# A change to a kernel

A Trainium2 kernel in raw Bass. Each change is traced through the code before it is run; then its result is given, and at the end why.

## The inputs

From the reference program:

~~~python
D_MODEL = 1024
BATCH = 1
SEQ = 512
DEPTH = 2
GRID_W = 64
CTX_LEN = 256
POOL_WINDOWS = (2, 4, 8, 16)
POOL_GROUPS = len(POOL_WINDOWS)
POOL_DIM = D_MODEL // 4
POOL_GROUP_DIM = POOL_DIM // POOL_GROUPS
HG_HEADS = 4
HG_DK = 128
HG_DV = (D_MODEL // 4) // HG_HEADS
HG_QK = HG_HEADS * HG_DK
HG_V = HG_HEADS * HG_DV
HG_CHUNK = 64
MLA_HEADS = 8
MLA_NOPE = 64
MLA_ROPE = 32
MLA_V = (D_MODEL // 2) // MLA_HEADS
MLA_Q_LORA = D_MODEL // 4
MLA_KV_LORA = D_MODEL // 8
MLA_QK = MLA_NOPE + MLA_ROPE
MLA_SCALE = MLA_QK ** -0.5
ROPE_BASE = 10000.0
Q_BLOCK = 128
MIX_DIM = POOL_DIM + HG_V + MLA_HEADS * MLA_V
COL_WIDTHS = (POOL_DIM, HG_QK, HG_QK, HG_QK, HG_V, HG_V, MLA_Q_LORA, MLA_KV_LORA, MLA_ROPE)
IN_DIM = sum(COL_WIDTHS)
COL_SPLITS = tuple(int(s) for s in np.cumsum(COL_WIDTHS)[:-1])
N_GROUPS = 4
EXPERTS_PER_GROUP = 8
N_EXPERTS = N_GROUPS * EXPERTS_PER_GROUP
TOP_K = 2
D_EXPERT = D_MODEL // 2
MOE_BLOCK = 128
ALPHA = (2 * DEPTH) ** 0.25
EPS = 1e-6
~~~

The reference program's inputs, by name, type and shape:

~~~text
x: float32 [1, 512, 1024]
c: float32 [1, 1024]
ctx: float32 [1, 256, 1024]
c_ctx: float32 [1024]
w_mod: float32 [2, 1024, 6144]
b_mod: float32 [2, 6144]
w_in: float32 [2, 1024, 2720]
pool_w: float32 [2, 4, 64, 64]
pool_scale: float32 [2, 256]
hg_lb_logits: float32 [2, 2, 512]
hg_norm_g: float32 [2, 256]
mla_q_norm_g: float32 [2, 256]
mla_w_uq: float32 [2, 256, 768]
mla_kv_norm_g: float32 [2, 128]
mla_w_ukv: float32 [2, 128, 1024]
w_out: float32 [2, 1024, 1024]
ln1_g: float32 [2, 1024]
ln1_b: float32 [2, 1024]
ln2_g: float32 [2, 1024]
ln2_b: float32 [2, 1024]
router_group_w: float32 [2, 1024, 4]
router_group_b: float32 [2, 4]
router_expert_w: float32 [2, 1024, 32]
router_expert_b: float32 [2, 32]
expert_w1: float32 [2, 32, 1024, 512]
expert_w3: float32 [2, 32, 1024, 512]
expert_w2: float32 [2, 32, 512, 1024]
~~~

## The kernel

This version passes the check below. Parts that the changes do not touch are left out, as marked.

~~~python
from contextlib import ExitStack
import numpy as np
import concourse.bass as bass
from concourse import mybir
F32 = mybir.dt.float32
U8 = mybir.dt.uint8
U32 = mybir.dt.uint32
I32 = mybir.dt.int32
ALU = mybir.AluOpType
ACT = mybir.ActivationFunctionType
AX = mybir.AxisListType
P = 128
D = 1024
DC = D // P
SEQ, CTX, DEPTH = 512, 256, 2
LT, CT = SEQ // P, CTX // P
NT = LT + CT
# ... lines 18 to 29 left out
MAXB = 44
SURE_BLOCKS = 2 * LT
ROWS_PER_LAYER = (NT, LT)
# ... lines 33 to 35 left out
SH1, SC1, G1, SH2, SC2, G2 = range(6)
# ... lines 37 to 81 left out
    def tick(self, key=None, by=1):
        self.count += by
        self.book[self.name, key] = self.count
        return self.sem, by
    def at(self, key=None):
        return self.sem, self.book.get((self.name, key), 1)
# ... lines 88 to 103 left out
class Kernel:
    def __init__(self, nc, io, book, ctx):
        self.nc, self.io, self.book = nc, io, book
        sb = lambda name, n, dt=F32: ctx.enter_context(nc.sbuf_tensor(name, [P, n], dt))
        self.x = sb("x", NT * D)[:, :].rearrange("p (t d) -> p t d", t=NT)
        self.feat = sb("feat", DC * NT * P)
        self.w = sb("w", 24576)
        self.tok = sb("tok", NT * TOKW)
        self.scr = sb("scr", 6144)
# ... lines 113 to 119 stand in the diff
        self.small = sb("small", 160)
        self.logits = sb("logits", NT * 36)
        self.gates = sb("gates", 2 * NT)
        self.routei = sb("routei", 256, U32)
        self.psum = ctx.enter_context(nc.psum_tensor("psum", [P, 4096], F32))
        self.h_dram = [nc.dram_tensor(f"h_rows{l}", (ROWS_PER_LAYER[l] * P, D), F32, kind="Internal").ap() for l in range(DEPTH)]
        self.y_dram = nc.dram_tensor("y_rows", (MAXB * P, D), F32, kind="Internal").ap()
        self.row_dram = [nc.dram_tensor(f"row_token{l}", (MAXB * P, 1), U32, kind="Internal").ap() for l in range(DEPTH)]
# ... lines 128 to 130 left out
    def sig(self, name, kind=Signal):
        if name not in self.signals:
            self.signals[name] = kind(self.ctx.enter_context(self.nc.semaphore(name)), name, self.book)
        return self.signals[name]
    def c(self, name):
        o, n = CONST[name]
        return self.const[:, o:o + n]
    def open_slot(self, pe, key):
        n = len(self.slots)
        self.slots.append(key)
        self.book["slot", key] = n % 4
        if n >= 4:
            self.wait_read(pe, self.slots[n - 4])
        return self.slot(key)
    def wait_read(self, pe, key):
        for who in ("psum_read_by_scalar", "psum_read_by_vector"):
            if (who, key) in self.book:
                pe.wait_ge(*self.sig(who).at(key))
    def slot(self, key):
        s = self.book.get(("slot", key), 0)
        return self.psum[:, s * 1024:(s + 1) * 1024]
    def full(self, key):
        return self.sig("psum_full").at(key)
    def ring(self, n, cols=512):
        return self.w[:, (n % 2) * 4096:(n % 2) * 4096 + DC * cols].rearrange("p (c n) -> p c n", c=DC)
# ... lines 156 to 163 left out
    def tokv(self, a, b):
        return self.tok[:, :].rearrange("p (t n) -> p t n", t=NT)[:, :, a:b]
    def row(self, n):
        return self.scr[:, n * D:(n + 1) * D] if n < 6 else self.tok[:, (n - 6) * D:(n - 5) * D]
# ... lines 168 to 170 left out
    def poolw(self):
        return self.w[0:64, 23680:23936]
    def router_w(self):
        return self.tok[:, 6144:6432].rearrange("p (c n) -> p c n", c=DC)
    def router_b(self):
# ... lines 176 to 181 stand in the diff
MOD_ROWS = ((R_G1L, G1, 0), (R_G1C, G1, 1), (R_SC2L, SC2, 0), (R_SH2L, SH2, 0), (R_SC2C, SC2, 1), (R_SH2C, SH2, 1),
            (R_G2L, G2, 0), (R_G2C, G2, 1))
# ... lines 184 to 189 stand in the diff
        return ("mod", l, n)
    if n < RING_OUT:
        s = n - RING_IN
        if s < 3:
            return ("proj", l, s, 3)
        return ("proj", l, s, (ROWS_PER_LAYER[l] if s == 3 else NT) - 1)
    return ("out", l, ROWS_PER_LAYER[l] - 1)
def sync_program(k, sp):
    io, nc = k.io, k.nc
    first = k.sig("first_loads")
    sp.dma_start(k.const[:, :], io["shape_const"]).then_inc(*first.tick("const", 16))
    for s, name in enumerate(("c", "c_ctx")):
        src = io[name] if s else io[name][0, :]
        sp.dma_start(k.cvec[:, :].rearrange("p (c s) -> p c s", s=2)[:, :, s], src.rearrange("(c p) -> p c", p=P),
                     allow_slow_non_contiguous=True).then_inc(*first.tick("c", 16))
    sp.dma_start(k.scr[:, 3072:3072 + 2 * len(LEVELS) * P], io["shape_masks"]).then_inc(*first.tick("masks", 16))
# ... lines 206 to 215 stand in the diff
            src, (a, w) = io["w_in"][l], IN_SLICES[n - RING_IN]
        else:
            src, a, w = io["w_out"][l], 512 * (n - RING_OUT), 512
# ... lines 219 to 230 stand in the diff
        for n in range(RING_IN + 2, RING_OUT):
            load_ring(l, n)
        sp.wait_ge(*k.full(("pool", l, 3)))
        mla_w = k.sig("mla_weights_loaded")
# ... lines 235 to 240 stand in the diff
        sp.wait_ge(*k.sig("psum_read_by_scalar").at(("mixed", l, ROWS_PER_LAYER[l] - 1)))
        for r, name in ((R_LN1G, "ln1_g"), (R_LN1B, "ln1_b"), (R_LN2G, "ln2_g"), (R_LN2B, "ln2_b")):
            sp.dma_start(k.row(r), io[name][l].partition_broadcast(P)).then_inc(*rows.tick(l, 16))
        for name, n, o in (("router_group_w", NG, 0), ("router_expert_w", NE, NG)):
            sp.dma_start(k.router_w()[:, :, o:o + n], io[name][l].rearrange("(c p) n -> p c n", p=P)).then_inc(*rows.tick(l, 16))
        for name, n, o in (("router_group_b", NG, 0), ("router_expert_b", NE, NG)):
            sp.dma_start(k.router_b()[:, o:o + n], io[name][l].partition_broadcast(P)).then_inc(*rows.tick(l, 16))
        for t in range(ROWS_PER_LAYER[l]):
            sp.wait_ge(*k.sig("h2_ready").at((l, t)))
            sp.dma_start(k.h_dram[l][t * P:(t + 1) * P, :], k.w[:, 20480 + (t % 2) * D:20480 + (t % 2 + 1) * D]) \
              .then_inc(*k.sig("h2_stored%d" % (t % 2)).tick((l, t), 16))
        moe_sync(k, sp, l)
    for s in ("out_stored",):
        sp.wait_ge(*k.sig(s).at("all"))
def matmuls(pe, out, pairs):
    for n, (a, b) in enumerate(pairs):
        ins = pe.matmul(out, a, b, start=(n == 0), stop=(n == len(pairs) - 1))
    return ins
def tensor_program(k, pe):
    full = k.sig("psum_full")
    ident = k.c("ident")
    ring_in = [k.sig("ring0_loaded"), k.sig("ring1_loaded")]
# ... lines 263 to 276 stand in the diff
            z = k.scr[:, (t % 2) * D:(t % 2 + 1) * D]
            for c in range(DC):
                ins = pe.transpose(ps[:, c * P:(c + 1) * P], z[:, c * P:(c + 1) * P], ident)
            ins.then_inc(*full.tick(("h", l, t)))
        for s in range(3):
            n = RING_IN + s
            pe.wait_ge(*ring_in[n % 2].at((l, n)))
            w = k.ring(n)
            cuts = ((0, 512), (512, 768)) if s or T == NT else ((0, 512),)
            for hd in range(HEADS_G):
                ps = k.open_slot(pe, ("proj", l, s, hd))
# ... lines 288 to 292 left out
        for s in range(3, 6):
            n = RING_IN + s
            pe.wait_ge(*ring_in[n % 2].at((l, n)))
# ... lines 296 to 316 left out
        pooled = k.feat[0:64, 3072:6144].rearrange("p (g t) -> p g t", g=4)
        for j in range(2):
            ps = k.open_slot(pe, ("poolout", l, j))
# ... lines 320 to 322 left out
            for g in (2 * j, 2 * j + 1):
                for a, b in ((0, 512), (512, 768))[:1 + (T == NT)]:
                    ins = matmuls(pe, ps[64 * (g % 2):64 * (g % 2) + 64, a:b], [(k.poolw()[:, 64 * g:64 * g + 64], pooled[:, g, a:b])])
# ... lines 326 to 332 stand in the diff
                ins = pe.matmul(ps[:, c * P:(c + 1) * P], m[:, v * DC + c, s:s + 1].to_broadcast([P, P]), ident, start=True, stop=True)
            ins.then_inc(*full.tick(("row", l, r)))
        for n in (RING_OUT, RING_OUT + 1):
            pe.wait_ge(*ring_in[n % 2].at((l, n)))
        for n in range(T + 1):
            if n < T:
                ps = k.open_slot(pe, ("out", l, n))
                if n == 0:
                    k.wait_read(pe, ("mixed", l, T - 1))
                for half in range(2):
                    w = k.ring(RING_OUT + half)
                    ins = matmuls(pe, ps[:, half * 512:half * 512 + 512],
                                  [(k.feat_c(c, n * P, (n + 1) * P), w[:, c, :]) for c in range(DC)])
                ins.then_inc(*full.tick(("out", l, n)))
            if n:
# ... lines 348 to 351 left out
                for c in range(DC):
                    ins = pe.transpose(ps[:, c * P:(c + 1) * P], z[:, c * P:(c + 1) * P], ident)
                ins.then_inc(*full.tick(("h2", l, t)))
                ps = k.open_slot(pe, ("logit", l, t))
                k.wait_read(pe, ("h2", l, t))
                h2t = k.w[:, 22528 + (t % 2) * D:22528 + (t % 2 + 1) * D].rearrange("p (c t) -> p c t", c=DC)
                rw = k.router_w()
                ins = matmuls(pe, ps[:, 0:36], [(h2t[:, c, :], rw[:, c, :]) for c in range(DC)])
                ins.then_inc(*full.tick(("logit", l, t)))
        ps = k.open_slot(pe, ("rank", l))
        pe.wait_ge(*k.sig("choices_ready").at(l))
        ch = k.choices(2)
        for t in range(T):
            ins = matmuls(pe, ps[:, t * 32:t * 32 + 32], [(k.c("ones"), ch[:, s, :]) for s in range(t)] + [(k.c("before"), ch[:, t, :])])
# ... lines 366 to 371 stand in the diff
        a, b = {4: (0, 256), 5: (256, 416)}[s]
# ... lines 373 to 383 stand in the diff
        for dr in range(2):
            ps = k.open_slot(pe, ("keys", l, hd, dr))
            pe.wait_ge(*k.sig("decayed").at((l, hd, dr)))
            for c in range(NT):
                ins = pe.transpose(ps[:, c * P:(c + 1) * P], dring(hd * 18 + dr)[:, c, :], ident)
            ins.then_inc(*full.tick(("keys", l, hd, dr)))
            ps = k.open_slot(pe, ("adds", l, hd, dr))
# ... lines 391 to 394 left out
        ps = k.open_slot(pe, ("diag", l, hd))
# ... lines 396 to 398 left out
        for m in range(2 * len(LEVELS)):
            ps = k.open_slot(pe, ("level", l, hd, m))
            pe.wait_ge(*k.sig("decayed").at((l, hd, 4 + m)))
            dz = dring(hd * 18 + 4 + m)
# ... lines 403 to 408 stand in the diff
        for c in range(T):
            terms = [(at[:, c, :], v[:, c, 64 * hd:64 * hd + 64])]
            for dr in range(2):
                n = TURNS[dr].index(c)
# ... lines 413 to 418 stand in the diff
            pe.wait_ge(*k.sig("readout_ready").at(l))
        for j in range(2):
            ins = pe.transpose(ps[:, j * P:(j + 1) * P], k.tokv(C_P, C_P + 256)[:, t, j * P:(j + 1) * P], ident)
        ins.then_inc(*full.tick(("readout", l, t)))
def tensor_attention(k, pe, l):
    full, ident, T = k.sig("psum_full"), k.c("ident"), ROWS_PER_LAYER[l]
# ... lines 425 to 428 left out
    for t in range(NT):
        ps = k.open_slot(pe, ("latent", l, t))
# ... lines 431 to 435 left out
        pe.transpose(ps[:, 2 * P:3 * P], ckv[:, t, :], ident).then_inc(*full.tick(("latent", l, t)))
# ... lines 437 to 447 left out
        ps = k.open_slot(pe, ("kv", l, t))
# ... lines 449 to 490 left out
        ps = k.open_slot(pe, ("mixed", l, t))
# ... lines 492 to 504 left out
def scalar_program(k, act):
    nc = k.nc
    step = k.sig("scalar_step")
    read = k.sig("psum_read_by_scalar")
# ... lines 509 to 512 left out
    def rstd(key, out, log, src, scale=1.0):
# ... lines 514 to 516 left out
    act.wait_ge(*k.sig("first_loads").at("masks"))
    act.activation(k.small[:, 0:16], k.cvec[:, :], ACT.Exp, scale=-1.0).then_inc(*k.sig("c_exp").tick())
    act.wait_ge(*k.sig("bound_gap").at())
# ... lines 520 to 528 stand in the diff
            s = 0 if t < LT else 1
            act.wait_ge(*k.full(("h", l, t)))
            ps = k.slot(("h", l, t))
            for c in range(4):
                ins = act.activation(k.feat_c(c, t * P, (t + 1) * P), ps[:, c * P:(c + 1) * P], ACT.Identity,
                                     scale=m[:, SC1 * DC + c, s:s + 1], bias=m[:, SH1 * DC + c, s:s + 1])
            ins.then_inc(*read.tick(("h", l, t)))
        tmp = lambda n, w: k.scr[:, n * 768:n * 768 + w]
        for s in range(3):
            w = tcols if s == 0 else NT * P
            for hd in range(HEADS_G):
                key = ("proj", l, s, hd)
                if s == 0:
                    act.wait_ge(*k.full(key))
                    if hd:
                        act.wait_ge(*k.sig("psum_read_by_vector").at(("proj", l, s, hd - 1)))
                    act.activation(tmp(0, w), k.slot(key)[:, 0:w], ACT.Exp, scale=-1.0).then_inc(*k.sig("q_exp").tick((l, hd)))
                else:
                    act.wait_ge(*k.sig("psum_read_by_vector").at(key))
# ... lines 548 to 550 left out
        act.wait_ge(*k.sig("y_cleared").at())
        for s, o in ((3, C_P), (4, C_V), (5, C_CQ)):
            for t in range(T if s == 3 else NT):
# ... lines 554 to 556 left out
                act.copy(k.tokv(o + a, o + b)[:, t, :], k.slot(key)[:, a:b]).then_inc(*read.tick(key))
        pooled = k.feat[0:64, 3072:6144].rearrange("p (g t) -> p g t", g=4)
        for g in range(4):
            act.wait_ge(*k.full(("pool", l, g)))
            act.copy(pooled[:, g, 0:tcols], k.slot(("pool", l, g))[0:64, 0:tcols]).then_inc(*read.tick(("pool", l, g)))
# ... lines 562 to 579 left out
        for r, _, _ in MOD_ROWS:
            act.wait_ge(*k.full(("row", l, r)))
            act.copy(k.row(r), k.slot(("row", l, r))).then_inc(*read.tick(("row", l, r)))
# ... lines 583 to 590 left out
        act.activation(k.feat[:, 672:672 + 4 * T], k.feat[:, 672:672 + 4 * T], ACT.Exp).then_inc(*k.sig("group_exp").tick(l))
        act.wait_ge(*k.sig("second_minus_first").at(l))
        act.activation(k.feat[:, 1160:1160 + T], k.feat[:, 1160:1160 + T], ACT.Exp).then_inc(*k.sig("second_exp").tick(l))
        moe_scalar(k, act, l)
# ... lines 595 to 600 stand in the diff
        act.wait_ge(*k.full(("logit", l, t - 2)))
    act.copy(k.w[:, 22528 + (t % 2) * D:22528 + (t % 2 + 1) * D], k.slot(("h2", l, t))).then_inc(*read.tick(("h2", l, t)))
def decay_end(k, l, n):
    hd, m = divmod(n, 18)
    if m < 2:
        return k.full(("keys", l, hd, m))
    if m < 4:
        return k.sig("decayed").at((l, hd, m))
    return k.full(("level", l, hd, m - 4))
# ... lines 610 to 616 stand in the diff
    for dr, x in enumerate((xf, xb)):
        ins = act.activation(k.small[:, SM_END + 24 * dr:SM_END + 24 * dr + 24].rearrange("p (h c) -> p h c", h=HEADS_G), x[:, :, :, P], ACT.Exp)
    ins.then_inc(*k.sig("ends_ready").tick(l))
    def exp(hd, m):
        n = hd * 18 + m
# ... lines 622 to 629 stand in the diff
            src = d[:, 0:c, :]
        act.activation(d[:, 0:c, :], src, ACT.Exp).then_inc(*k.sig("decay_ready").tick((l, hd, m)))
    def keys(hd, dr):
# ... lines 633 to 635 left out
        act.copy(kt, k.slot(("keys", l, hd, dr))[:, 0:768]).then_inc(*read.tick(("keys", l, hd, dr)))
    for hd in range(HEADS_G):
# ... lines 638 to 640 left out
        keys(hd, 0)
        exp(hd, 3)
# ... lines 643 to 648 stand in the diff
def scalar_attention(k, act, l, rstd):
    T = ROWS_PER_LAYER[l]
    read = k.sig("psum_read_by_scalar")
# ... lines 652 to 656 left out
        key = ("latent", l, t)
# ... lines 658 to 662 left out
    for t in range(NT):
# ... lines 664 to 670 left out
        key = ("kv", l, t)
# ... lines 672 to 678 left out
        key = ("kT", l, t)
        act.wait_ge(*k.full(key))
        act.copy(k.mla(1)[:, :, t * P:(t + 1) * P], k.slot(key)[0:QK, :].rearrange("p (h t) -> p h t", h=HEADS_A)).then_inc(*read.tick(key))
# ... lines 682 to 701 left out
        key = ("mixed", l, t)
# ... lines 703 to 705 left out
def vector_program(k, dve):
    step = k.sig("vector_step")
    read = k.sig("psum_read_by_vector")
# ... lines 709 to 723 left out
    link(dve.tensor_scalar(e, e, 1.0, None, ALU.add))
    link(dve.reciprocal(e, e))
    dve.tensor_tensor(k.cvec[:, :], k.cvec[:, :], e, ALU.mult).then_inc(*k.sig("c_ready").tick())
    dve.wait_ge(*k.sig("first_loads").at("masks"))
    link(dve.tensor_copy(k.masks[:, :], k.scr[:, 3072:3072 + 2 * len(LEVELS) * P]))
    dve.wait_ge(*k.sig("x_loaded").at())
    dve.tensor_copy(k.routei[:, 240:240 + NT], k.c("token"))
# ... lines 731 to 737 stand in the diff
        if l:
            dve.wait_ge(*k.sig("moe_done").at(l - 1))
        for dr in range(2):
# ... lines 741 to 756 stand in the diff
                if t >= 2:
                    dve.wait_ge(*k.full(("h", l, t - 2)))
                dve.wait_ge(*k.sig("rstd_ready").at(("h", l, NT - 1)))
                dve.tensor_scalar(k.scr[:, (t % 2) * D:(t % 2 + 1) * D], k.x[:, t, :], mv(k)[:, t, 0:1],
                                  k.stats[:, ST_RSTD + t:ST_RSTD + t + 1], ALU.subtract, ALU.mult).then_inc(*k.sig("z_ready").tick((l, t)))
            if t:
# ... lines 763 to 766 left out
                for c in range(4, 8):
                    ins = dve.tensor_scalar(k.feat_c(c, u * P, (u + 1) * P), ps[:, c * P:(c + 1) * P],
                                            m[:, SC1 * DC + c, s:s + 1], m[:, SH1 * DC + c, s:s + 1], ALU.mult, ALU.add)
                ins.then_inc(*read.tick(("h", l, u)))
        tmp = lambda n, w: k.scr[:, n * 768:n * 768 + w]
        for s in range(3):
            w = tcols if s == 0 else NT * P
            for hd in range(HEADS_G):
# ... lines 775 to 785 left out
                dve.tensor_scalar(tmp(1, w), ps, -Z_MIN, 0.0, ALU.add, ALU.min).then_inc(*read.tick(key))
# ... lines 787 to 802 left out
        dve.wait_ge(*k.sig("psum_read_by_scalar").at(("hgout", l, HEADS_G - 1)))
        link(dve.tensor_tensor(sq, o, o, ALU.mult))
        dve.tensor_reduce(k.small[:, SM_SS:SM_SS + n], k.scr[:, 0:T * 256].rearrange("p (n e) -> p n e", e=DV_G), AX.X, ALU.add) \
           .then_inc(*k.sig("variance_ready").tick(("hg", l)))
        dve.wait_ge(*k.sig("gate_exp").at(l))
        link(dve.tensor_scalar(gs, gs, 1.0, None, ALU.add))
        link(dve.reciprocal(gs, gs))
        link(dve.tensor_tensor(gs, gs, g, ALU.mult))
        dve.wait_ge(*k.sig("rstd_ready").at(("hg", l)))
# ... lines 812 to 817 stand in the diff
        moe_vector(k, dve, l)
        for t in range(T):
            xa, xb = (k.feat[:, n * D:(n + 1) * D] for n in (2 * (t % 2), 2 * (t % 2) + 1))
            dve.wait_ge(*k.sig("y_gathered%d" % (t % 2)).at((l, t)))
            link(dve.tensor_scalar(xb, xb, k.gates[:, NT + t:NT + t + 1], None, ALU.mult))
            link(dve.scalar_tensor_tensor(xa, xa, k.gates[:, t:t + 1], xb, ALU.mult, ALU.add))
            link(dve.tensor_tensor(xa, xa, k.row(R_G2L if t < LT else R_G2C), ALU.mult))
            dve.scalar_tensor_tensor(k.x[:, t, :], k.x[:, t, :], ALPHA, xa, ALU.mult, ALU.add).then_inc(*k.sig("y_used").tick((l, t)))
            dve.wait_ge(*k.sig("y_used").at((l, t)))
            statistics(("post2", l, t), t)
            link(normalise(k.x[:, t, :], ("post2", l, t), t))
# ... lines 829 to 834 stand in the diff
        lg = k.logits[:, 0:16].rearrange("p (l n) -> p l n", l=DEPTH)
        mx, e0, e1, p0 = (k.logits[:, 16 + 8 * n:24 + 8 * n] for n in range(4))
# ... lines 837 to 840 left out
        link(dve.tensor_tensor(mx, e0, e1, ALU.add))
# ... lines 842 to 844 left out
        link(dve.tensor_tensor(e1, p0, e1, ALU.add))
# ... lines 846 to 848 left out
    dve.tensor_scalar(c[:, K_OML:K_OML + 8], c[:, K_LB:K_LB + 8], -1.0, 1.0, ALU.mult, ALU.add)
    link(dve.tensor_scalar(c[:, K_IND:K_IND + 8], c[:, K_LB:K_LB + 8], 0.0, None, ALU.is_equal))
def halves(ap, h):
    return ap.rearrange("p c (b t) -> p c b t", t=2 * h)
# ... lines 853 to 862 stand in the diff
    decayed = k.sig("decayed")
    dve.wait_ge(*k.sig("ends_ready").at(l))
    for hd in range(HEADS_G):
        q, kf, kb = (a[:, hd] for a in arrays)
        for m, (src, out) in enumerate(((kf, None), (kb, None), (q, qd[:, 0]), (q, qd[:, 1]))):
            d = dring(hd * 18 + m)
# ... lines 869 to 873 left out
        for dr in range(2):
            key = ("adds", l, hd, dr)
            dve.wait_ge(*k.full(key))
            for n in range(NT - 1):
                c = TURNS[dr][n]
                add = k.slot(key)[:, c * 64:(c + 1) * 64]
# ... lines 880 to 886 left out
        key = ("diag", l, hd)
        dve.wait_ge(*k.full(key))
        dve.tensor_copy(at[:, 0:T, :], k.slot(key)[:, 0:T * P].rearrange("p (c t) -> p c t", c=T)).then_inc(*read.tick(key))
        for m in range(2 * len(LEVELS) + 1):
            if m < 2 * len(LEVELS):
                h, dr = LEVELS[m // 2], m % 2
                d = halves(dring(hd * 18 + 4 + m)[:, 0:T, :], h)
# ... lines 894 to 898 left out
            if m:
                key = ("level", l, hd, m - 1)
                dve.wait_ge(*k.full(key))
# ... lines 902 to 907 stand in the diff
    small = k.small
    dve.wait_ge(*k.sig("readout_ready").at(l))
    for o, w, n, key in ((C_CQ, 256, T, "cq"), (C_CKV, 128, NT, "ckv")):
# ... lines 911 to 914 left out
        dve.tensor_reduce(small[:, s:s + n], sq, AX.X, ALU.add).then_inc(*k.sig("variance_ready").tick((key, l)))
    for o, w, n, key in ((C_CQ, 256, T, "cq"), (C_CKV, 128, NT, "ckv")):
# ... lines 917 to 919 left out
        ins = dve.tensor_tensor(v, v, small[:, r:r + n].unsqueeze(2).to_broadcast([P, n, w]), ALU.mult)
# ... lines 921 to 934 left out
    for t in range(NT):
        if t < T:
            if t < LT:
                dve.wait_ge(*k.sig("psum_read_by_scalar").at(("q", l, t)))
# ... lines 939 to 944 left out
        dve.tensor_copy(kt[:, :, NOPE:QK], kr.to_broadcast([P, HEADS_A, ROPE])).then_inc(*k.sig("k_roped").tick((l, t)))
# ... lines 946 to 950 left out
    for n in range(len(turns) + 1):
        if n < len(turns):
# ... lines 953 to 957 left out
            if n >= 4:
                dve.wait_ge(*k.sig("psum_read_by_scalar").at(("score", l) + turns[n - 4]))
# ... lines 960 to 962 left out
        if n:
# ... lines 964 to 966 left out
            dve.wait_ge(*k.sig("psum_read_by_scalar").at(("score", l, hd, t)))
            if n >= 5:
                dve.wait_ge(*k.sig("psum_read_by_scalar").at(("pv", l) + turns[n - 5]))
# ... lines 970 to 976 left out
def vector_post_mixer(k, dve, l, link, statistics, normalise):
    T = ROWS_PER_LAYER[l]
    read = k.sig("psum_read_by_vector")
    dve.wait_ge(*k.sig("norm_rows_loaded").at(l))
    dve.wait_ge(*k.sig("psum_read_by_scalar").at(("row", l, R_G2C)))
    def logits(t):
        key = ("logit", l, t)
        dve.wait_ge(*k.full(key))
        dve.tensor_tensor(k.logits[:, 36 * t:36 * t + 36], k.slot(key)[:, 0:36], k.router_b(), ALU.add).then_inc(*read.tick(key))
    for t in range(T):
        ctx = t >= LT
        z = k.w[:, 20480 + (t % 2) * D:20480 + (t % 2 + 1) * D]
        key = ("out", l, t)
# ... lines 990 to 1004 left out
        dve.tensor_tensor(z, z, k.row(R_SH2C if ctx else R_SH2L), ALU.add).then_inc(*k.sig("h2_ready").tick((l, t)))
# ... lines 1006 to 1010 left out
def vector_route(k, dve, l, link):
    T = ROWS_PER_LAYER[l]
    read = k.sig("psum_read_by_vector")
# ... lines 1014 to 1024 left out
    place, prod = (f[:, o:o + 192].rearrange("p (t e) -> p t e", t=NT)[:, 0:T, :] for o in (1280, 1472))
# ... lines 1026 to 1032 left out
        ins = dve.max(gm[:, t, :], gl[:, t, :])
    link(ins)
    dve.tensor_tensor(eg, lg[:, :, 0:NG], gm[:, :, 0:1].to_broadcast([P, T, NG]), ALU.subtract).then_inc(*k.sig("group_logits_ready").tick(l))
    for t in range(T):
        ins = dve.max_index(gi[:, t, :], gm[:, t, :], gl[:, t, :])
# ... lines 1038 to 1045 left out
        ins = dve.max(ev[:, t, :], le[:, t, :])
# ... lines 1047 to 1049 left out
        ins = dve.max_index(ei[:, t, :], ev[:, t, :], le[:, t, :])
# ... lines 1051 to 1053 left out
        ins = dve.tensor_tensor(k.choices(j)[:, 0:T, :], iota.unsqueeze(1).to_broadcast([P, T, NE]), ef[:, :, j:j + 1].to_broadcast([P, T, NE]), ALU.is_equal)
    link(ins)
    dve.tensor_tensor(k.choices(2)[:, 0:T, :], k.choices(0)[:, 0:T, :], k.choices(1)[:, 0:T, :], ALU.add).then_inc(*k.sig("choices_ready").tick(l))
# ... lines 1057 to 1063 left out
    key = ("rank", l)
# ... lines 1065 to 1072 left out
    dve.tensor_tensor(place, rank, base.unsqueeze(1).to_broadcast([P, T, NE]), ALU.add).then_inc(*read.tick(key))
# ... lines 1074 to 1077 left out
        ins = dve.tensor_copy(ri[:, RI_SLOT + NT * j:RI_SLOT + NT * j + T], rows[:, NT * j:NT * j + T])
# ... lines 1079 to 1082 left out
    link(dve.tensor_reduce(by, cmp, AX.X, ALU.add))
    link(dve.tensor_scalar(by, by, float(NE - 1), None, ALU.min))
    dve.tensor_copy(ri[:, RI_TABLE:RI_TABLE + MAXB], by)
    link(dve.tensor_scalar(tn, k.c("pairs"), pend[:, NE - 1:NE], None, ALU.is_lt))
    link(dve.tensor_reduce(tc, tn, AX.X, ALU.add))
    dve.tensor_copy(ri[:, RI_TURNS:RI_TURNS + 1], tc).then_inc(*k.sig("table_ready").tick(l))
    dve.wait_ge(*k.sig("table_ready").at(l))
def pool_program(k, pool):
    io = k.io
    step = k.sig("pool_step")
    cols_in = k.sig("columns_loaded")
    def link(ins):
        ins.then_inc(*step.tick())
        pool.wait_ge(*step.last())
    def col(dst, src):
        pool.dma_start(dst, src, allow_slow_non_contiguous=True)
    for l in range(DEPTH):
        c = lambda o, n: k.cols[:, 32 * l + o:32 * l + o + n]
        for dst, src in ((k.bmod[:, 48 * l:48 * l + 48], io["b_mod"][l].rearrange("(j p) -> p j", p=P)),
                         (c(K_PS, 2), io["pool_scale"][l].rearrange("(j p) -> p j", p=P)),
                         (c(K_HN, 2), io["hg_norm_g"][l].rearrange("(j p) -> p j", p=P)),
                         (c(K_QN, 2), io["mla_q_norm_g"][l].rearrange("(j p) -> p j", p=P)),
                         (c(K_KN, 1), io["mla_kv_norm_g"][l].rearrange("(j p) -> p j", p=P)),
                         (k.logits[:, 8 * l:8 * l + 8], io["hg_lb_logits"][l].rearrange("r (h p) -> p (r h)", p=P))):
            pool.dma_start(dst, src, allow_slow_non_contiguous=True).then_inc(*cols_in.tick(0, 16))
# ... lines 1108 to 1133 stand in the diff
                elif m == 3:
                    ins = pool.tensor_tensor(d[:, 0:T, :], xb[:, 0:T, P:P + 1].to_broadcast([P, T, P]), xb[:, 0:T, 0:P], ALU.subtract)
                else:
# ... lines 1137 to 1140 left out
                    mid = mid.to_broadcast([P, T, P // (2 * h), h])
# ... lines 1142 to 1173 left out
def moe_sync(k, sp, l):
    io = k.io
# ... lines 1176 to 1178 left out
    sp.wait_ge(*k.sig("table_ready").at(l))
    sp.wait_ge(*k.full(("rank", l)))
    for p in range(2):
        sp.wait_ge(*k.sig("h2_stored%d" % p).at((l, T - 2 + (T + p) % 2)))
        sp.sem_inc(gu[p].sem, gu[p].per())
        sp.sem_inc(dn[p].sem, dn[p].per())
    turns = block_turns(k, sp, l)
    with sp.Fori(0, turns) as i:
        for p in range(2):
            e = sp.value_load(k.routei[0:1, bass.ds(i * 2 + (RI_TABLE + p), 1)], min_val=0, max_val=NE - 1)
            sp.wait_ge(*pe.before(("gate_up", p), i))
            for which, name in ((0, "expert_w1"), (1, "expert_w3")):
                sp.dma_start(wbuf(k, p, which), io[name][l, bass.ds(e, 1)].rearrange("e (p c) n -> p (e c n)", p=P)).then_inc(*gu[p].tick(None, 16))
            sp.wait_ge(*pe.before(("down", p), i))
            sp.dma_start(wbuf(k, p, 2), io["expert_w2"][l, bass.ds(e, 1)].rearrange("e (p c) n -> p (e c n)", p=P)).then_inc(*dn[p].tick(None, 16))
    for s in gu + dn:
        s.close()
    if l == DEPTH - 1:
        for t in range(LT):
            sp.wait_ge(*k.sig("x_ready").at((l, t)))
            sp.dma_start(io["out"][0, t * P:(t + 1) * P, :], k.x[:, t, :]).then_inc(*k.sig("out_stored").tick("all", 16))
# ... lines 1200 to 1230 left out
def moe_tensor(k, pe, l):
    ident = k.c("ident")
    sig, act, dve = (lsig(k, n, l) for n in ("moe_tensor", "moe_scalar", "moe_vector"))
    gu, dn = ([lsig(k, "%s_loaded%d_" % (n, p), l) for p in range(2)] for n in ("gate_up", "down"))
    xin = [lsig(k, "rows_gathered%d_" % p, l) for p in range(2)]
    slot = lambda n: k.psum[:, n * 1024:(n + 1) * 1024]
    for key in k.slots[-4:]:
# ... lines 1238 to 1278 left out
def moe_scalar(k, act, l):
    sig, pe, dve = (lsig(k, n, l) for n in ("moe_scalar", "moe_tensor", "moe_vector"))
    stored = [lsig(k, "y_stored%d_" % p, l) for p in range(2)]
    slot = lambda n: k.psum[:, n * 1024:(n + 1) * 1024]
# ... lines 1283 to 1287 left out
    with act.Fori(0, turns) as i:
        for p in range(2):
            act.wait_ge(*pe.now(("x", p), i))
            act.wait_ge(*pe.before(("gate_up", p), i))
            act.copy(k.feat[:, X_T[p]:X_T[p] + D], slot(0)).then_inc(*sig.tick(("x_t", p)))
# ... lines 1293 to 1295 left out
        for p in range(2):
            act.wait_ge(*pe.now(("down", p), i))
            act.wait_ge(*stored[p].before(None, i))
            act.copy(k.feat[:, Y_ROWS[p]:Y_ROWS[p] + 512], slot(3)[:, 0:512]).then_inc(*sig.tick(("y", p)))
            act.wait_ge(*sig.now(("y", p), i))
            act.wait_ge(*dve.now(("y", p), i))
            act.dma_start(k.y_dram.rearrange("(b p) d -> p b d", p=P)[:, bass.ds(i * 2 + p, 1), :],
                          k.feat[:, Y_ROWS[p]:Y_ROWS[p] + D].unsqueeze(1)).then_inc(*stored[p].tick(None, 16))
    for s in [sig] + stored:
        s.close()
def moe_vector(k, dve, l):
    sig, pe, act = (lsig(k, n, l) for n in ("moe_vector", "moe_tensor", "moe_scalar"))
    stored = [lsig(k, "y_stored%d_" % p, l) for p in range(2)]
    slot = lambda n: k.psum[:, n * 1024:(n + 1) * 1024]
    dve.sem_inc(sig.sem, sig.per())
    turns = block_turns(k, dve, l)
    with dve.Fori(0, turns) as i:
        for p in range(2):
            g, u = slot(1 + p)[:, 0:DE], slot(1 + p)[:, 512:512 + DE]
            e, h = k.scr[:, GATE_EXP[p]:GATE_EXP[p] + DE], k.scr[:, HID[p]:HID[p] + DE]
            def silu():
                dve.wait_ge(*act.now(("exp", p), i))
                dve.tensor_scalar(e, e, 1.0, None, ALU.add).then_inc(*sig.tick(("one", p)))
# ... lines 1319 to 1333 left out
def y_copy(k, dve, sig, pe, stored, slot, p, i):
    dve.wait_ge(*pe.now(("down", p), i))
    dve.wait_ge(*stored[p].before(None, i))
    dve.tensor_copy(k.feat[:, Y_ROWS[p] + 512:Y_ROWS[p] + D], slot(3)[:, 512:1024]).then_inc(*sig.tick(("y", p)))
# ... lines 1338 to 1360 left out
def kernel(**inputs):
# ... lines 1362 to 1367 left out
    for _ in range(2):
        nc = bacc.Bacc("TRN2", target_bir_lowering=False, num_devices=1)
        io = {n.removeprefix("in_"): nc.dram_tensor(n, a.shape, mybir.dt.from_np(a.dtype), kind="ExternalInput").ap()
              for n, a in arrays.items()}
        io["out"] = nc.dram_tensor("out", (1, SEQ, D), F32, kind="ExternalOutput").ap()
# ... lines 1373 to 1375 left out
~~~

## The check

Each version is built for the chip and then run in the instruction-level simulator with its race detector on. The run must end, and the outputs must be finite and agree with the reference within bounds. A version can fail by a data race, a semaphore race, a deadlock, NaN or inf, wrong values, a read of memory that it has not written, or a refusal by the build. The simulator fills memory that was never written with NaN and refuses most reads of bytes that still belong to an earlier tile.

## Change 1, to the kernel above

~~~diff
--- before.py
+++ after.py
@@ -113,7 +113,7 @@
         self.const = sb("const", CONSTW)
         self.masks = sb("masks", 2 * len(LEVELS) * P, U8)
         self.cvec = sb("cvec", DC * 2)
-        self.modc = sb("modc", 48 * 2)
+        self.modc = sb("modc", 48 * 2 * DEPTH)
         self.bmod = sb("bmod", 48 * DEPTH)
         self.cols = sb("cols", 32 * DEPTH)
         self.stats = sb("stats", 64)
@@ -176,6 +176,10 @@
         return self.tok[:, 6432:6468]
     def choices(self, n):
         return self.feat[:, n * 192:(n + 1) * 192].rearrange("p (t e) -> p t e", t=NT)
+    def mod(self, l):
+        return self.modc[:, 96 * l:96 * l + 96].rearrange("p (j s) -> p j s", s=2)
+    def mod_row(self, n):
+        return self.scr[0:2, 5632:6144] if n % 2 else self.feat[0:2, 2304:2816]
     def latent(self):
         return self.w[:, 20480:22784].rearrange("p (c t) -> p c t", c=3)
 R_G1L, R_LN1G, R_LN1B, R_G1C, R_SC2L, R_SH2L, R_SC2C, R_SH2C, R_G2L, R_G2C, R_LN2G, R_LN2B = range(12)
@@ -184,6 +188,13 @@
 K_PS, K_HN, K_QN, K_KN, K_LB, K_OML, K_IND = 0, 2, 4, 6, 8, 16, 24
 TURNS = ((4, 5, 0, 1, 2, 3), (5, 4, 3, 2, 1, 0))
 RING_MOD, RING_IN, RING_OUT, RING_N = 0, 12, 18, 20
+RING_ORDER = [(0, n) for n in range(RING_IN)]
+for _l in range(DEPTH):
+    RING_ORDER += [(_l, n) for n in range(RING_IN, RING_OUT)]
+    RING_ORDER += [(_l + 1, n) for n in range(RING_IN) if _l + 1 < DEPTH]
+    RING_ORDER += [(_l, n) for n in range(RING_OUT, RING_N)]
+MOD_LEVELS = (2, 7, 12)
+RING_D = 4
 IN_SLICES = ((I_Q, 512), (I_ZF, 512), (I_ZB, 512), (I_P, 256), (I_V, 512), (I_CQ, 416))
 def last_reader(l, n):
     if n < RING_IN:
@@ -206,10 +217,11 @@
     ring_in = [k.sig("ring0_loaded"), k.sig("ring1_loaded")]
     x_in = k.sig("x_loaded")
     def load_ring(l, n):
-        if n >= 2:
-            sp.wait_ge(*k.full(last_reader(l, n - 2)))
-        elif l:
+        place = RING_ORDER.index((l, n))
+        if l and n in (RING_IN, RING_IN + 1):
             sp.wait_ge(*k.sig("moe_done").at(l - 1))
+        elif place >= 2:
+            sp.wait_ge(*k.full(last_reader(*RING_ORDER[place - 2])))
         if n < RING_IN:
             src, a, w = io["w_mod"][l], 512 * n, 512
         elif n < RING_OUT:
@@ -219,12 +231,14 @@
         sp.dma_start(k.ring(n, w), src.rearrange("(c p) n -> p c n", p=P)[:, :, a:a + w]) \
           .then_inc(*ring_in[n % 2].tick((l, n), 16))
     for l in range(DEPTH):
-        for n in range(2):
-            load_ring(l, n)
         if l == 0:
+            for n in range(2):
+                load_ring(l, n)
             sp.dma_start(k.x[:, 0:LT, :], io["x"][0].rearrange("(t p) d -> p t d", p=P)).then_inc(*x_in.tick(None, 16))
             sp.dma_start(k.x[:, LT:NT, :], io["ctx"][0].rearrange("(t p) d -> p t d", p=P)).then_inc(*x_in.tick(None, 16))
-        for n in range(2, RING_IN + 2):
+            for n in range(2, RING_IN):
+                load_ring(l, n)
+        for n in range(RING_IN, RING_IN + 2):
             load_ring(l, n)
         sp.wait_ge(*k.sig("psum_read_by_vector").at(("h", l, 0)))
         sp.dma_start(k.scr[:, 3072:3072 + 20 * P], io["shape_bands"]).then_inc(*k.sig("bands_loaded").tick(l, 16))
@@ -235,6 +249,9 @@
         sp.dma_start(k.scr[:, 3072:4608].rearrange("p (c n) -> p c n", c=2),
                      io["mla_w_uq"][l].rearrange("(c p) n -> p c n", p=P)).then_inc(*mla_w.tick(l, 16))
         sp.dma_start(k.scr[:, 4608:5632], io["mla_w_ukv"][l]).then_inc(*mla_w.tick(l, 16))
+        if l + 1 < DEPTH:
+            for n in range(RING_IN):
+                load_ring(l + 1, n)
         for n in range(RING_OUT, RING_N):
             load_ring(l, n)
         rows = k.sig("norm_rows_loaded")
@@ -263,14 +280,13 @@
     pe.wait_ge(*k.sig("first_loads").at("masks"))
     for l in range(DEPTH):
         T = ROWS_PER_LAYER[l]
-        pe.wait_ge(*k.sig("c_ready").at())
-        cv = k.cvec[:, :].rearrange("p (c s) -> p c s", s=2)
-        for n in range(RING_IN):
-            pe.wait_ge(*ring_in[n % 2].at((l, n)))
-            w, ps = k.ring(n), k.open_slot(pe, ("mod", l, n))
-            for j in range(4):
-                ins = matmuls(pe, ps[:, 2 * j:2 * j + 2], [(w[:, c, j * P:(j + 1) * P], cv[:, c, :]) for c in range(DC)])
-            ins.then_inc(*full.tick(("mod", l, n)))
+        if l == 0:
+            pe.wait_ge(*k.sig("c_ready").at())
+            for n in range(RING_IN + 1):
+                if n < RING_IN:
+                    tensor_mod(k, pe, l, n)
+                if n:
+                    tensor_mod_columns(k, pe, l, n - 1)
         for t in range(NT):
             ps = k.open_slot(pe, ("h", l, t))
             pe.wait_ge(*k.sig("z_ready").at((l, t)))
@@ -326,7 +342,7 @@
             ins.then_inc(*full.tick(("poolout", l, j)))
         tensor_hgrn(k, pe, l)
         tensor_attention(k, pe, l)
-        m = k.modc[:, :].rearrange("p (j s) -> p j s", s=2)
+        m = k.mod(l)
         for r, v, s in MOD_ROWS:
             ps = k.open_slot(pe, ("row", l, r))
             for c in range(DC):
@@ -366,6 +382,17 @@
         ins = matmuls(pe, ps[:, 512:544], [(k.c("ones"), ch[:, s, :]) for s in range(T)])
         ins.then_inc(*full.tick(("rank", l)))
         moe_tensor(k, pe, l)
+def tensor_mod(k, pe, l, n):
+    pe.wait_ge(*k.sig("ring%d_loaded" % (n % 2)).at((l, n)))
+    w, ps = k.ring(n), k.open_slot(pe, ("mod", l, n))
+    cv = k.cvec[:, :].rearrange("p (c s) -> p c s", s=2)
+    matmuls(pe, ps[0:2, 0:512], [(cv[:, c, :], w[:, c, :]) for c in range(DC)]).then_inc(*k.sig("psum_full").tick(("mod", l, n)))
+def tensor_mod_columns(k, pe, l, n):
+    ps = k.open_slot(pe, ("modcol", l, n))
+    k.wait_read(pe, ("mod", l, n))
+    for j in range(4):
+        ins = pe.transpose(ps[:, 2 * j:2 * j + 2], k.mod_row(n)[:, j * P:(j + 1) * P], k.c("ident")[0:2, 0:2])
+    ins.then_inc(*k.sig("psum_full").tick(("modcol", l, n)))
 def token_cut(l, s, t):
     a, b = 0, IN_SLICES[s][1]
     if ROWS_PER_LAYER[l] <= t:
@@ -373,11 +400,11 @@
     return a, b
 def tensor_hgrn(k, pe, l):
     full, ident, T = k.sig("psum_full"), k.c("ident"), ROWS_PER_LAYER[l]
-    dring = lambda n: k.scr[:, (n % 3) * 768:(n % 3) * 768 + 768].rearrange("p (c t) -> p c t", c=NT)
+    dring = lambda n: k.scr[:, (n % RING_D) * 768:(n % RING_D + 1) * 768].rearrange("p (c t) -> p c t", c=NT)
     kt = k.feat[:, 3072:3840].rearrange("p (c t) -> p c t", c=NT)
     st = k.feat[:, 3840:4608].rearrange("p (d c e) -> p d c e", d=2, c=NT)
     qd = k.feat[:, 4608:6144].rearrange("p (d c t) -> p d c t", d=2, c=NT)
-    at = k.scr[:, 2304:3072].rearrange("p (c t) -> p c t", c=NT)
+    at = k.feat[:, 1536:2304].rearrange("p (c t) -> p c t", c=NT)
     q, kf, kb = (k.hg(n).rearrange("p h (c t) -> p h c t", c=NT) for n in range(3))
     v = k.tokv(C_V, C_V + 256)
     for hd in range(HEADS_G):
@@ -403,6 +430,11 @@
             for c in range(T):
                 ins = pe.matmul(ps[:, c * P:(c + 1) * P], dz[:, c, :], dz[:, c, :], start=True, stop=True)
             ins.then_inc(*full.tick(("level", l, hd, m)))
+            if m in MOD_LEVELS and l + 1 < DEPTH:
+                n = 3 * hd + MOD_LEVELS.index(m)
+                if n:
+                    tensor_mod_columns(k, pe, l + 1, n - 1)
+                tensor_mod(k, pe, l + 1, n)
         ps = k.open_slot(pe, ("hgout", l, hd))
         k.wait_read(pe, ("adds", l, hd, 1))
         k.wait_read(pe, ("level", l, hd, 2 * len(LEVELS) - 1))
@@ -413,6 +445,8 @@
                 terms += [(qd[:, dr, c, :], st[:, dr, n, :])] if n else []
             ins = matmuls(pe, ps[:, c * 64:(c + 1) * 64], terms)
         ins.then_inc(*full.tick(("hgout", l, hd)))
+    if l + 1 < DEPTH:
+        tensor_mod_columns(k, pe, l + 1, RING_IN - 1)
     for t in range(T):
         ps = k.open_slot(pe, ("readout", l, t))
         if t == 0:
@@ -520,9 +554,12 @@
     act.activation(k.logits[:, 24:40], k.logits[:, 24:40], ACT.Exp).then_inc(*k.sig("bound_exp").tick())
     for l in range(DEPTH):
         T = ROWS_PER_LAYER[l]
-        m = k.modc[:, :].rearrange("p (j s) -> p j s", s=2)
+        m = k.mod(l)
         col = lambda n: k.cols[:, 32 * l + n:32 * l + n + 1]
         tcols = T * P
+        if l == 0:
+            for n in range(RING_IN):
+                scalar_mod(k, act, l, n)
         rstd(("h", l, NT - 1), k.stats[:, ST_RSTD:ST_RSTD + NT], k.stats[:, ST_LOG:ST_LOG + NT], mv(k)[:, :, 1])
         act.wait_ge(*k.sig("mod_ready").at(l))
         for t in range(NT):
@@ -595,6 +632,11 @@
         for t in range(T):
             one = lambda o: k.stats[:, o + t:o + t + 1]
             rstd(("post2", l, t), one(ST_RSTD), one(ST_LOG), mv(k)[:, t, 1:2])
+def scalar_mod(k, act, l, n):
+    act.wait_ge(*k.full(("mod", l, n)))
+    if n >= 2:
+        act.wait_ge(*k.full(("modcol", l, n - 2)))
+    act.copy(k.mod_row(n), k.slot(("mod", l, n))[0:2, 0:512]).then_inc(*k.sig("psum_read_by_scalar").tick(("mod", l, n)))
 def h2_copy(k, act, l, t, read):
     act.wait_ge(*k.full(("h2", l, t)))
     if t >= 2:
@@ -610,7 +652,7 @@
 def scalar_hgrn(k, act, l, link):
     T = ROWS_PER_LAYER[l]
     read = k.sig("psum_read_by_scalar")
-    dring = lambda n: k.scr[:, (n % 3) * 768:(n % 3) * 768 + 768].rearrange("p (c t) -> p c t", c=NT)
+    dring = lambda n: k.scr[:, (n % RING_D) * 768:(n % RING_D + 1) * 768].rearrange("p (c t) -> p c t", c=NT)
     xf, xb = k.prefix(0), k.prefix(1)
     kt = k.feat[:, 3072:3840]
     act.wait_ge(*k.sig("head_done").at((l, 2, HEADS_G - 1)))
@@ -622,8 +664,8 @@
         d = dring(n)
         c = NT if m < 2 else T
         if m in (1, 2):
-            if n >= 3:
-                act.wait_ge(*decay_end(k, l, n - 3))
+            if n >= RING_D:
+                act.wait_ge(*decay_end(k, l, n - RING_D))
             src = xb[:, hd, 0:c, 0:P] if m == 1 else xf[:, hd, 0:c, 1:P + 1]
         else:
             act.wait_ge(*k.sig("gap_ready").at((l, hd, m)))
@@ -643,6 +685,9 @@
         keys(hd, 1)
         for m in range(4, 18):
             exp(hd, m)
+            for i, level in enumerate(MOD_LEVELS):
+                if l + 1 < DEPTH and m - 4 == min(level + 2, 13):
+                    scalar_mod(k, act, l + 1, 3 * hd + i)
         act.wait_ge(*k.full(("hgout", l, hd)))
         act.copy(k.tokv(64 * hd, 64 * hd + 64)[:, 0:T, :], k.slot(("hgout", l, hd))[:, 0:T * 64].rearrange("p (t n) -> p t n", t=T)) \
            .then_inc(*read.tick(("hgout", l, hd)))
@@ -731,7 +776,7 @@
     for l in range(DEPTH):
         T = ROWS_PER_LAYER[l]
         tcols = T * P
-        m = k.modc[:, :].rearrange("p (j s) -> p j s", s=2)
+        m = k.mod(l)
         col = lambda n: k.cols[:, 32 * l + n:32 * l + n + 1]
         for t in range(NT):
             statistics(("h", l, t), t)
@@ -741,16 +786,9 @@
             dve.memset(k.prefix(dr)[:, :, :, 0:1], 0.0)
         lower_bound(k, dve, l, link)
         dve.wait_ge(*k.sig("columns_loaded").at(l))
-        for n in range(RING_IN):
-            key = ("mod", l, n)
-            dve.wait_ge(*k.full(key))
-            b = k.bmod[:, 48 * l + 4 * n:48 * l + 4 * n + 4].unsqueeze(2).to_broadcast([P, 4, 2])
-            dve.tensor_tensor(m[:, 4 * n:4 * n + 4, :], k.slot(key)[:, 0:8].rearrange("p (j s) -> p j s", s=2), b, ALU.add) \
-               .then_inc(*read.tick(key))
-        dve.wait_ge(*read.at(("mod", l, RING_IN - 1)))
-        for v in (SC1, SC2):
-            ins = dve.tensor_scalar(m[:, v * DC:(v + 1) * DC, :], m[:, v * DC:(v + 1) * DC, :], 1.0, None, ALU.add)
-        ins.then_inc(*k.sig("mod_ready").tick(l))
+        if l == 0:
+            for n in range(RING_IN):
+                vector_mod(k, dve, l, n)
         dve.wait_ge(*k.sig("mod_ready").at(l))
         for t in range(NT + 1):
             if t < NT:
@@ -812,6 +850,8 @@
         gs4, rs = gs.rearrange("p t (h e) -> p t h e", e=DV_G), k.small[:, SM_RS:SM_RS + n].rearrange("p (t h) -> p t h", t=T)
         link(dve.tensor_tensor(gs4, gs4, rs.unsqueeze(3).to_broadcast([P, T, HEADS_G, DV_G]), ALU.mult))
         dve.tensor_tensor(o, o, gs, ALU.mult).then_inc(*k.sig("readout_ready").tick(l))
+        if l + 1 < DEPTH:
+            vector_mod(k, dve, l + 1, RING_IN - 1)
         vector_attention(k, dve, l, link)
         vector_post_mixer(k, dve, l, link, statistics, normalise)
         vector_route(k, dve, l, link)
@@ -829,6 +869,17 @@
             link(dve.tensor_tensor(k.x[:, t, :], k.x[:, t, :], k.row(R_LN2G), ALU.mult))
             dve.tensor_tensor(k.x[:, t, :], k.x[:, t, :], k.row(R_LN2B), ALU.add).then_inc(*k.sig("x_ready").tick((l, t)))
         dve.wait_ge(*k.sig("x_ready").at((l, T - 1)))
+def vector_mod(k, dve, l, n):
+    key, m, read = ("modcol", l, n), k.mod(l), k.sig("psum_read_by_vector")
+    dve.wait_ge(*k.full(key))
+    b = k.bmod[:, 48 * l + 4 * n:48 * l + 4 * n + 4].unsqueeze(2).to_broadcast([P, 4, 2])
+    dve.tensor_tensor(m[:, 4 * n:4 * n + 4, :], k.slot(key)[:, 0:8].rearrange("p (j s) -> p j s", s=2), b, ALU.add) \
+       .then_inc(*read.tick(key))
+    if n == RING_IN - 1:
+        dve.wait_ge(*read.at(key))
+        for v in (SC1, SC2):
+            ins = dve.tensor_scalar(m[:, v * DC:(v + 1) * DC, :], m[:, v * DC:(v + 1) * DC, :], 1.0, None, ALU.add)
+        ins.then_inc(*k.sig("mod_ready").tick(l))
 def lower_bound(k, dve, l, link):
     if l == 0:
         dve.wait_ge(*k.sig("columns_loaded").at(0))
@@ -853,10 +904,10 @@
 def vector_hgrn(k, dve, l, link):
     T = ROWS_PER_LAYER[l]
     read = k.sig("psum_read_by_vector")
-    dring = lambda n: k.scr[:, (n % 3) * 768:(n % 3) * 768 + 768].rearrange("p (c t) -> p c t", c=NT)
+    dring = lambda n: k.scr[:, (n % RING_D) * 768:(n % RING_D + 1) * 768].rearrange("p (c t) -> p c t", c=NT)
     st = k.feat[:, 3840:4608].rearrange("p (d c e) -> p d c e", d=2, c=NT)
     qd = k.feat[:, 4608:6144].rearrange("p (d c t) -> p d c t", d=2, c=NT)
-    at = k.scr[:, 2304:3072].rearrange("p (c t) -> p c t", c=NT)
+    at = k.feat[:, 1536:2304].rearrange("p (c t) -> p c t", c=NT)
     arrays = [k.hg(n).rearrange("p h (c t) -> p h c t", c=NT) for n in range(3)]
     ends = k.small[:, SM_END:SM_END + 48].rearrange("p (d h c) -> p d h c", d=2, h=HEADS_G)
     masks = k.masks[:, :].rearrange("p (m t) -> p m t", t=P)
@@ -902,6 +953,9 @@
                 dve.wait_ge(*read.at(("level", l, hd, m - 2) if m > 1 else ("diag", l, hd)))
                 dve.copy_predicated(at[:, 0:T, :], masks[:, m - 1, :].unsqueeze(1).to_broadcast([P, T, P]),
                                     k.slot(key)[:, 0:T * P].rearrange("p (c t) -> p c t", c=T)).then_inc(*read.tick(key))
+                n = 3 * hd + (MOD_LEVELS.index(m - 1) if m - 1 in MOD_LEVELS else 0)
+                if l + 1 < DEPTH and m - 1 in MOD_LEVELS and n:
+                    vector_mod(k, dve, l + 1, n - 1)
 def vector_attention(k, dve, l, link):
     T = ROWS_PER_LAYER[l]
     read = k.sig("psum_read_by_vector")
@@ -1108,26 +1162,27 @@
     pool.memset(k.routei[:, RI_ROWS:RI_ROWS + MAXB], 0).then_inc(*k.sig("rows_zero").tick())
     pool.memset(k.tok[:, 0:D], 0.0).then_inc(*k.sig("rows_zero").tick())
     pool.wait_ge(*k.sig("rows_zero").at())
-    pool.dma_start(k.y_dram.rearrange("(b p) d -> p b d", p=P)[:, SURE_BLOCKS:MAXB, :],
-                   k.tok[:, 0:D].unsqueeze(1).to_broadcast([P, MAXB - SURE_BLOCKS, D])).then_inc(*k.sig("y_cleared").tick(None, 16))
     for l in range(DEPTH):
         pool.dma_start(k.row_dram[l].rearrange("(b p) o -> p (b o)", p=P), k.routei[:, RI_ROWS:RI_ROWS + MAXB],
                        allow_slow_non_contiguous=True).then_inc(*k.sig("rows_cleared").tick(None, 16))
     pool.wait_ge(*k.sig("rows_cleared").at())
+    pool.wait_ge(*k.full(("mod", 0, RING_IN - 1)))
+    pool.dma_start(k.y_dram.rearrange("(b p) d -> p b d", p=P)[:, SURE_BLOCKS:MAXB, :],
+                   k.tok[:, 0:D].unsqueeze(1).to_broadcast([P, MAXB - SURE_BLOCKS, D])).then_inc(*k.sig("y_cleared").tick(None, 16))
     for l in range(DEPTH):
         T = ROWS_PER_LAYER[l]
         if l:
             pool.wait_ge(*k.sig("moe_done").at(l - 1))
         pool.dma_start(k.poolw().rearrange("p (g d) -> p g d", g=4), io["pool_w"][l].rearrange("g c d -> c g d")).then_inc(*cols_in.tick(l, 16))
         gap = k.sig("gap_ready")
-        dring = lambda n: k.scr[:, (n % 3) * 768:(n % 3) * 768 + 768].rearrange("p (c t) -> p c t", c=NT)
+        dring = lambda n: k.scr[:, (n % RING_D) * 768:(n % RING_D + 1) * 768].rearrange("p (c t) -> p c t", c=NT)
         pool.wait_ge(*k.sig("head_done").at((l, 2, HEADS_G - 1)))
         for hd in range(HEADS_G):
             xf, xb = (k.prefix(dr)[:, hd] for dr in range(2))
             for m in (0, 3) + tuple(range(4, 18)):
                 n = hd * 18 + m
-                if n >= 3:
-                    pool.wait_ge(*decay_end(k, l, n - 3))
+                if n >= RING_D:
+                    pool.wait_ge(*decay_end(k, l, n - RING_D))
                 d = dring(n)
                 if m == 0:
                     ins = pool.tensor_tensor(d, xf[:, :, P:P + 1].to_broadcast([P, NT, P]), xf[:, :, 1:P + 1], ALU.subtract)
~~~

### Trace

1. Hunks in order.
 - `modc` doubles to 192 columns. `mod(l)` slices it. `mod_row(n)` names two places on partitions 0:2, scr 5632:6144 (odd) and feat 2304:2816 (even).
 - `RING_ORDER`, `MOD_LEVELS` and `RING_D = 4` are new. `load_ring` now waits by place in that order.
 - Sync loads layer 1's modulation slices before the two RING_OUT slices of layer 0.
 - PE: `tensor_mod` writes a 2 x 512 row and `tensor_mod_columns` transposes it. Layer 0 runs them up front, layer 1 inside HGRN.
 - `dring` grows to scr 0:3072, and `at` moves to feat 1536:2304.
 - ACT: `scalar_mod` copies the row from PSUM. DVE: `vector_mod` adds the bias.
 - Pool: the `y_cleared` DMA moves behind a new wait on `("mod", 0, RING_IN - 1)`.

2. Space. `modc` adds 96 fp32, or 384 bytes a partition. The total cannot be formed from the printed lines, and the growth is small.

3. Ring order. Places 0..11 are (0,0..11), 12..17 are (0,12..17), 18..29 are (1,0..11), 30..31 are (0,18..19), and 32..37 are (1,12..17). Parity alternates throughout, so place-2 is always the same half of the ring. (1,0) waits for `("proj", 0, 4, 5)`, the last reader of (0,16). (0,18) waits for `("mod", 1, 10)`. (1,12) and (1,13) wait for `moe_done`. Each load follows the reader of the bytes it overwrites, and that reader had itself waited for the preceding DMA's full 16 on the same semaphore. No two loads share one count in flight.

4. Operands of the new matmul. `cv[:, c, :]` is stationary, 128 x 2, and `w[:, c, :]` is moving, 128 x 512. The output `ps[0:2, 0:512]` fills one 2 KiB bank, which is the limit that the Trainium skill's PSUM page sets for one matmul. The transposes take 2 x 128 against a 2 x 2 identity and write 128 x 2 fp32, unit step. ACT reads PSUM fp32 and writes SBUF. All are legal.

5. Does `mod_row` overlap live data? Bands end at 3072+2560=5632 and the MLA weights at 5632, so the odd place starts just past both. z uses scr 0:2048. In the prologue the even place is in feat, and ACT writes feat_c only after `mod_ready`, which follows the vector read of modcol 11. Inside HGRN, `at` ends at 2304, where the even row starts, and kt starts at 3072. The contents of hidden helpers such as `hg` and `prefix` are not printed, so their places stay open here.

6. Reuse of a row place. `scalar_mod` for n waits for `full(("modcol", l, n - 2))`, the last reader of that place. `tensor_mod_columns` waits by `wait_read` for the ACT copy. The pair is closed in both directions.

7. PE prologue, slots by index: mod0=0, mod1=1, modcol0=2, mod2=3, modcol1=4, mod3=5, modcol2=6. Index 4 waits for ACT's read of mod0, and index 5 for ACT's read of mod1. Index 6 waits for the reader of index 2, which is `vector_mod(0, 0)`. So PE cannot pass modcol2 until DVE has read modcol0, and mod 11 lies well behind that point.

8. What does DVE need before `vector_mod(0, 0)`? The line ahead of it is `dve.wait_ge(*k.sig("columns_loaded").at(l))` with l = 0, and `lower_bound` has the same wait earlier, `at(0)`. The value is whatever count was last booked under key 0.

9. Count the ticks under key 0. The column loop has six DMAs per layer, `cols_in.tick(0, 16)`, over two layers: 12 x 16 = 192. After it, in Pool's layer loop, `k.poolw()` is loaded with `cols_in.tick(l, 16)`. For l = 0 the key is 0 again, and `tick` does `self.book[self.name, key] = self.count`, so the booked value becomes 208. Layer 1's tick goes under key 1 as 224. The kernel is traced twice, and keys such as `self.book.get(("slot", key), 0)` are meaningful to earlier readers only if the book survives to the second trace. Whichever of Pool and DVE is traced first there, `at(0)` gives 208.

10. Where is the 13th DMA issued? In Pool's program order it comes after `pool.wait_ge(*k.sig("rows_cleared").at())`, then the new `pool.wait_ge(*k.full(("mod", 0, RING_IN - 1)))`, then the y DMA, then the layer loop. The DMA that brings 192 to 208 cannot be issued until mod 11 of layer 0 is full.

11. Close the cycle. Pool waits for PE's tick of mod 11. PE stands in `open_slot` for modcol2, waiting for DVE's read of modcol0. DVE stands at `columns_loaded` >= 208 with only 192 ever arriving. The missing 16 come from Pool behind its wait. Before the change Pool had no wait on PE there, so 208 was reached independently. Could another engine supply it? `columns_loaded` is ticked in the printed lines only through Pool's `cols_in`. The cycle stands on every schedule.

12. Could ACT free PE instead? The modcol slots are read only by `vector_mod`; ACT copies only mod rows. It gives no way out.

13. The remaining places. HGRN interleave, hd = 0: after level 2 PE issues mod 0, whose slot waits for the level-0 read. ACT copies it after exp of level 4, which needs level 0 full. Level 6 then takes that slot. Middle trip, hd = 1: at level 2 PE issues modcol2 and mod3, and DVE reads modcol2 at m = 3. Last trip: level 12 of hd 3 issues modcol10 and mod11. ACT copies mod11 after exp of level 13, modcol11 follows hgout, and DVE reads it after `readout_ready`'s producer. No cycle shows there.

14. `dring` with four places: ACT and Pool both wait for `decay_end(k, l, n - RING_D)`, matching n % 4. The buffers end at 3072, where the bands and MLA weights begin. `at` in feat is read by the hgout matmuls before PE issues the readout transposes, and ACT's writes to feat chunks wait on those by the usual full signal; the exact copy lines are left out.

15. Weighing. The ring order, row places and PSUM slots hold as far as printed. The new Pool wait closes a four-link loop through the shared key 0 of `columns_loaded`, met in the prologue, whatever the timing. The forecast is a hang: DVE, PE and Pool stop, and the others follow.

Verdict before the run: it deadlocks (chance of passing: 3 in 100).

### Result

The version deadlocked.

~~~text
DeadlockException: Deadlock detected!
simulate(): machine quiescent with 55 timeline(s) still parked — deadlock:
  core 0 I-10876: parked on SemWait { wait: SyncWait { sync_type: semaphore, id: 100, ant_name: Some("psum_full"), wait_mode: sem_ge_imm, wait_value: Some(22), wait_reg: None }, receive_overhead_ns: 8 }
  core 0 I-11527: parked on SemWait { wait: SyncWait { sync_type: semaphore, id: 100, ant_name: Some("psum_full"), wait_mode: sem_ge_imm, wait_value: Some(4), wait_reg: None }, receive_overhead_ns: 0 }
  core 0 I-5592: parked on SemWait { wait: SyncWait { sync_type: semaphore, id: 140, ant_name: Some("bound_gap"), wait_mode: sem_ge_imm, wait_value: Some(1), wait_reg: None }, receive_overhead_ns: 8 }
  core 0 I-7389: parked on SemWait { wait: SyncWait { sync_type: semaphore, id: 109, ant_name: Some("columns_loaded"), wait_mode: sem_ge_imm, wait_value: Some(208), wait_reg: None }, receive_overhead_ns: 7 }
[cut]
~~~

## Trying a fix

Step 11 found it: `columns_loaded` 208 is DVE's wait, and `psum_full` 22, mod 11's count, is Pool's. Likely ACT waits at `bound_gap` 1, so PE stops earlier than step 11 says. The cut message names no engines. Layer 0's `poolw()` DMA must precede Pool's wait, leaving every key intact.

~~~diff
--- before.py
+++ after.py
@@ -1167,7 +1167,4 @@
                        allow_slow_non_contiguous=True).then_inc(*k.sig("rows_cleared").tick(None, 16))
     pool.wait_ge(*k.sig("rows_cleared").at())
-    pool.wait_ge(*k.full(("mod", 0, RING_IN - 1)))
-    pool.dma_start(k.y_dram.rearrange("(b p) d -> p b d", p=P)[:, SURE_BLOCKS:MAXB, :],
-                   k.tok[:, 0:D].unsqueeze(1).to_broadcast([P, MAXB - SURE_BLOCKS, D])).then_inc(*k.sig("y_cleared").tick(None, 16))
     for l in range(DEPTH):
         T = ROWS_PER_LAYER[l]
@@ -1175,4 +1172,8 @@
             pool.wait_ge(*k.sig("moe_done").at(l - 1))
         pool.dma_start(k.poolw().rearrange("p (g d) -> p g d", g=4), io["pool_w"][l].rearrange("g c d -> c g d")).then_inc(*cols_in.tick(l, 16))
+        if l == 0:
+            pool.wait_ge(*k.full(("mod", 0, RING_IN - 1)))
+            pool.dma_start(k.y_dram.rearrange("(b p) d -> p b d", p=P)[:, SURE_BLOCKS:MAXB, :],
+                           k.tok[:, 0:D].unsqueeze(1).to_broadcast([P, MAXB - SURE_BLOCKS, D])).then_inc(*k.sig("y_cleared").tick(None, 16))
         gap = k.sig("gap_ready")
         dring = lambda n: k.scr[:, (n % RING_D) * 768:(n % RING_D + 1) * 768].rearrange("p (c t) -> p c t", c=NT)
~~~

The thirteenth DMA now needs nothing from PE, as in the passing version, so 208 arrives and DVE, ACT and PE can fill mod 11. The `y_dram` clear still waits for that slice, and ACT still waits for `y_cleared` before it writes `tok`. No count or space changes. The remaining risk is a fault that the early hang hid, such as an overlap of `mod_row` or the moved `at` with bytes placed by left-out lines. Chance of passing: 83 in 100.

The patched version passed the check.

The pass confirms that issuing layer 0's `k.poolw()` load ahead of the wait for mod 11 removes the deadlock, though the patched version was not run on a chip. It does not prove each untouched hunk alone. The patch cures the deadlock and gives up nothing: the `y_dram` clear still waits for mod 11. With a key of their own, column waits with a booked total of 192 would also break the loop. No other printed place shows the slip.

## Why change 1 failed

An unmet wait parks every later instruction of its engine's program, so a wait may not stand ahead of an increment that its own producer needs. The code and the message bear this out, and the Trainium skill's hang page lists unsatisfiable waits as a cause, so a chip would hang too (not run). Before the change, Pool had no wait on PE between the column loads and layer 0's `k.poolw()` load. Only the increment of `bound_gap` is in left-out lines, likely in `lower_bound` behind DVE's wait.

The trace in hindsight. The trace's forecast was right, and steps 9 to 11 reached the new wait and the missing 16.

Step 11 is false in one link: "PE stands in `open_slot` for modcol2". PE stops earlier, at modcol0's `wait_read` of mod 0, because ACT has not copied that row. Sync's wait for mod 2, before ring load 4, agrees with this, since PE has ticked only mod 0 and mod 1. Step 12's "ACT copies only mod rows" holds for the modulation slots, but it missed that ACT is itself in the loop. Step 15's "DVE, PE and Pool stop, and the others follow" treats ACT as a follower.

Step 13 is false in "whose slot waits for the level-0 read": four slots before mod 0 is diag.

Steps 5 and 14 left doubts on unprinted lines. The deadlock does not settle them, nor the HGRN interleave, but the patched version keeps these parts unchanged and passed the check.

To carry over. When a wait is inserted into an in-order queue, list the increments issued behind it and take each wait's booked total, since a load in a later loop may share the key; then follow whether the awaited event needs one of them.
